# A change to a kernel

A Trainium2 kernel in Tile for eight cores. Each change is traced through the code before it is run; then its result is given, and at the end why.

## The inputs

From the reference program:

~~~python
D_MODEL = 2048
BATCH = 1
SEQ = 256
DEPTH = 1
N_META = 16
HEAD_DIM = 64
MIX_WIDTH = D_MODEL
RWKV_WIDTH = MIX_WIDTH // 2
SB_WIDTH = MIX_WIDTH - RWKV_WIDTH
RWKV_HEADS = RWKV_WIDTH // HEAD_DIM
SB_HEADS = SB_WIDTH // HEAD_DIM
DECAY_LORA = 64
ICLR_LORA = 64
GATE_LORA = 160
RWKV_COLS = 3 * RWKV_WIDTH + DECAY_LORA + ICLR_LORA + GATE_LORA
SB_COLS = 3 * SB_WIDTH
IN_COLS = RWKV_COLS + SB_COLS
D_FF = ((8 * D_MODEL // 3 + 255) // 256) * 256
CONV_WIDTH = 3
SB_BLOCK = 128
DEEPNORM_ALPHA = (2.0 * DEPTH) ** 0.25
DEEPNORM_BETA = (8.0 * DEPTH) ** -0.25
LN_EPS = 1e-5
GN_EPS = 64e-5
RMS_EPS = 1e-6
kernel_name = "hymba_rwkv7_stickbreak_deepnorm_convffn"
_first_inputs = setup_float32
_narrow_inputs = setup_float32
~~~

The reference program's inputs, by name, type and shape, before any split over the cores:

~~~text
x: bfloat16 [1, 256, 2048]
meta_tokens: bfloat16 [16, 2048]
emb_ln_g: bfloat16 [2048]
emb_ln_b: bfloat16 [2048]
w_in: bfloat16 [1, 2048, 6432]
rwkv_mu: bfloat16 [1, 3360]
rwkv_w0: bfloat16 [1, 1024]
rwkv_w2: bfloat16 [1, 64, 1024]
rwkv_a0: bfloat16 [1, 1024]
rwkv_a2: bfloat16 [1, 64, 1024]
rwkv_g2: bfloat16 [1, 160, 1024]
rwkv_k_k: bfloat16 [1, 1024]
rwkv_k_a: bfloat16 [1, 1024]
rwkv_r_k: bfloat16 [1, 16, 64]
rwkv_gn_g: bfloat16 [1, 1024]
rwkv_gn_b: bfloat16 [1, 1024]
sb_norm_g: bfloat16 [1, 1024]
w_out: bfloat16 [1, 2048, 2048]
ln1_g: bfloat16 [1, 2048]
ln1_b: bfloat16 [1, 2048]
ffn_w_up: bfloat16 [1, 2048, 11264]
ffn_conv_w: bfloat16 [1, 3, 5632]
ffn_conv_b: bfloat16 [1, 5632]
ffn_w_down: bfloat16 [1, 5632, 2048]
ln2_g: bfloat16 [1, 2048]
ln2_b: bfloat16 [1, 2048]
~~~

## The kernel

This version passes the check below. Parts that the changes do not touch are left out, as marked.

~~~python
import math
import ml_dtypes
import numpy as np
import concourse.bass as bass
import concourse.tile as tile
from concourse import mybir
AF = mybir.ActivationFunctionType
OP = mybir.AluOpType
BF = mybir.dt.bfloat16
F32 = mybir.dt.float32
GR = [list(range(8))]
T = 272
T0 = 14
N1 = T - T0
ALPHA = 2.0 ** 0.25
LAM = math.exp(-0.5)
CH = [(0, 96), (96, 192), (192, 272)]
D_FF = 5632
FF = 704
def input_shard_spec():
    A = ("core_a", "core_b", "hbm")
    return {
        "rwkv_w0": (None, A), "rwkv_a0": (None, A), "rwkv_k_k": (None, A), "rwkv_k_a": (None, A),
        "rwkv_gn_g": (None, A), "rwkv_gn_b": (None, A), "sb_norm_g": (None, A),
        "rwkv_w2": (None, None, A), "rwkv_a2": (None, None, A), "rwkv_g2": (None, None, A),
        "rwkv_r_k": (None, A, None), "w_out": (None, None, A),
        "ffn_conv_w": (None, None, A), "ffn_conv_b": (None, A), "ffn_w_down": (None, A, None),
    }
class _Consts:
    def __init__(self):
        self.cols, self.off, self.n = [], {}, 0
    def add(self, name, a):
        b = np.zeros((128, a.shape[1]), np.float32)
        b[: a.shape[0]] = a
        self.off[name] = (self.n, a.shape[1])
        self.cols.append(b)
        self.n += a.shape[1]
    def table(self):
        return np.concatenate(self.cols, axis=1)
def _consts():
    i = np.arange(128)
    c = _Consts()
    blk = (i[:, None] // 64 == i[None, :] // 64).astype(np.float32)
    c.add("blk", blk)
    c.add("cen", np.eye(128) - blk / 64)
    c.add("blk64", blk / 64)
    c.add("ntri", -(i[:, None] >= i[None, :]).astype(np.float32))
    c.add("nones", -np.ones((128, 128)))
    s = np.arange(96)
    su = (s[:, None] < s[None, :]).astype(np.float32)
    iu = (s[:, None] <= s[None, :]).astype(np.float32)
    off = lambda m: ((s[:, None] // (2 * m) == s[None, :] // (2 * m)) & (s[:, None] // m % 2 == 1) & (s[None, :] // m % 2 == 0)).astype(np.float32)
    c.add("m2", np.concatenate([-su, -off(1)], axis=1))
    c.add("m3", np.concatenate([iu, su, iu], axis=1))
    c.add("lv1t", off(1).T + np.eye(96))
    c.add("id4", np.concatenate([np.eye(96)] * 4, axis=1))
    for m in (2, 4, 8, 16, 32, 64):
        c.add("lv%d" % m, off(m) + np.eye(96))
    sel = np.zeros((128, 64))
    for p in range(128):
        for t in range(2):
            sel[p, t * 32 + 2 * (p % 16) + t] = -1
    c.add("sel", sel)
    f = _Consts()
    f.add("avg8", (i[:, None] // 8 == i[None, :] // 8) / 8.0)
    f.add("avg4", (i[:, None] % 32 == i[None, :] % 32) / 4.0)
    return c, f
HOP, SPAN = 0.18, 0.15
def _schedule(tasks, banks, start):
    names = list(tasks)
    users = {n: [] for n in names}
    readers = {}
    for n in names:
        for q in tasks[n]["needs"]:
            users[q].append(n)
        for x in tasks[n]["reads"]:
            readers.setdefault(x, set()).add(n)
    rank = {}
    def crit(n):
        if n not in rank:
            rank[n] = min(tasks[n]["cost"].values()) + tasks[n]["bias"] + max([crit(u) + HOP for u in users[n]], default=0.0)
        return rank[n]
    for n in names:
        crit(n)
    free, done, eng = dict(start), {}, {}
    slots = {t: [None] * k for t, k in banks.items()}
    nxt = {t: 0 for t in banks}
    order, left = [], set(names)
    def slot_free(tile):
        if tile is None:
            return 0.0
        r = readers[tile]
        return max(done[q] for q in r) + HOP if all(q in done for q in r) else None
    def place(n):
        t = tasks[n]
        if any(q not in done for q in t["needs"]):
            return None
        at, use, tags = t["at"], dict(nxt), []
        for x in t["opens"]:
            best = None
            for tag, k in banks.items():
                if use[tag] - nxt[tag] >= k:
                    continue
                f = slot_free(slots[tag][use[tag] % k])
                if f is not None and (best is None or f < best[0]):
                    best = (f, tag)
            if best is None:
                return None
            at = max(at, best[0])
            tags.append(best[1])
            use[best[1]] += 1
        opts = []
        for e, c in t["cost"].items():
            s = max([at, free.get(e, 0.0)] + [done[q] + (0.0 if eng[q] == e else HOP) for q in t["needs"]])
            opts.append((s + c, s, e))
        f, s, e = min(opts)
        return s, e, f, tags
    while left:
        cand = {}
        for n in sorted(left):
            p = place(n)
            if p:
                cand.setdefault(p[1], []).append((p[0], -rank[n], n, p))
        picks = []
        for e, l in cand.items():
            lo = min(l)[0]
            picks.append(min((x for x in l if x[0] <= lo + SPAN), key=lambda x: (x[1], x[0])))
        s, _, n, (s, e, f, tags) = min(picks)
        free[e], done[n], eng[n] = f, f, e
        for x, tag in zip(tasks[n]["opens"], tags):
            slots[tag][nxt[tag] % banks[tag]] = x
            nxt[tag] += 1
        left.remove(n)
        order.append((s, len(order), n, e, tags))
    return [(n, e, tags, s) for s, _, n, e, tags in sorted(order)]
def kernel(tc, ins, outs):
    _kernel(tc, ins, outs)
def _kernel(tc, ins, outs, dbg=None):
    nc = tc.nc
    V, S, G, P = nc.vector, nc.scalar, nc.gpsimd, nc.tensor
    out = outs[0]
    cb, cf = _consts()
    tab = nc.inline_tensor(cb.table().astype(ml_dtypes.bfloat16), name="ctab")
    tabf = nc.inline_tensor(cf.table().astype(np.float32), name="ftab")
    with tc.sbuf_pool(name="sb", bufs=1) as pool, tc.psum_pool(name="ps", bufs=1) as pp, tc.manual_schedule():
        def sb(name, shape, dt=BF, tag=None, bufs=None):
            if tag is None:
                return pool.tile(shape, dt, name=name)
            return pool.tile(shape, dt, name=name, tag=tag, bufs=bufs)
        def ps(shape=(128, 512), dt=F32, tag="ps"):
            return pp.tile(list(shape), dt, name=tag, tag=tag, bufs={"ps": 4, "pz": 2, "pj": 2}[tag])
        def dump(name, ap):
            if dbg is not None and name in dbg:
                nc.sync.dma_start(out=dbg[name][:], in_=ap)
        X01 = sb("X01", [128, 2, 2048], tag="xf", bufs=1)
        x0, x1 = X01[:, 0, :], X01[:, 1, :]
        nc.sync.dma_start(out=x0, in_=ins["x"][0, 0:128, :])
        nc.sync.dma_start(out=x1, in_=ins["x"][0, 128:256, :])
        xm = sb("xm", [128, 256])
        rA, rB, rC, rD = sb("rA", [32, 128]), sb("rB", [32, 128]), sb("rC", [64, 128]), sb("rD", [32, 128])
        nc.scalar.dma_start(out=xm[:], in_=ins["meta_tokens"][:, :].rearrange("t (c f) -> (t c) f", f=256))
        nc.scalar.dma_start(out=rA[0:16, :], in_=ins["emb_ln_g"][:].rearrange("(k p) -> k p", p=128))
        nc.scalar.dma_start(out=rA[16:32, :], in_=ins["emb_ln_b"][:].rearrange("(k p) -> k p", p=128))
        CF = sb("cf", [128, cf.n], F32)
        nc.sync.dma_start(out=CF[:], in_=tabf[:, :])
        pid = nc.sync.partition_id()
        pidv = nc.vector.partition_id()
        pidg = nc.gpsimd.partition_id()
        S.preload_act_table_set("natural_log_exp_and_others")
        w_in = ins["w_in"][0]
        wl = sb("wl", [128, 16, 288], tag="wl", bufs=1)
        nc.sync.dma_start(out=wl[:], in_=w_in[:, 3072:3360].rearrange("(k p) n -> p k n", p=128))
        W = {}
        Wall = sb("Wall", [128, 6, 16, 128], tag="big", bufs=1)
        CB = sb("cb", [128, cb.n])
        def loadw(n, o):
            W[n] = Wall[:, len(W)]
            nc.sync.dma_start(out=W[n], in_=w_in[:, bass.ds(pid * 128 + o, 128)].rearrange("(k p) n -> p k n", p=128))
        C = lambda n: CB[0:96 if n[0] in "ml" else 128, cb.off[n][0]: cb.off[n][0] + cb.off[n][1]]
        Cf = lambda n: CF[:, cf.off[n][0]: cf.off[n][0] + cf.off[n][1]]
        idt = sb("idt", [128, 128])
        ident = idt[:]
        G.memset(ident, 1.0)
        G.affine_select(ident, ident, [[1, 128]], OP.is_equal, 0.0, base=0, channel_multiplier=-1)
        V.memset(rB[:], 0.0)
        V.memset(rC[:], 0.0)
        V.memset(rD[:], 0.0)
        onef = sb("onef", [1, 1], F32)
        V.memset(onef[:], 1.0)
        eps = sb("eps", [128, 5], F32)
        V.memset(eps[:, 0:1], 1e-5)
        V.memset(eps[:, 1:2], 64e-5)
        V.memset(eps[:, 2:3], 1e-6)
        V.memset(eps[:, 4:5], 40.0)
        V.memset(eps[:, 3:4], 8 * math.log(2.0))
        mu = ins["rwkv_mu"]
        w2a2 = sb("w2a2", [128, 128])
        G.dma_start(out=rB[0:3, :], in_=mu[0, 0:3072].rearrange("(k c) -> k c", c=1024)[:, bass.ds(pidg * 128, 128)])
        G.dma_start(out=rB[3:5, :], in_=mu[0, 3072:3328].rearrange("(k p) -> k p", p=128))
        for r, n in ((5, "rwkv_w0"), (6, "rwkv_a0"), (7, "rwkv_k_k"), (8, "rwkv_k_a")):
            G.dma_start(out=rB[r:r + 1, :], in_=ins[n][0:1, :])
        G.dma_start(out=rB[9:10, 0:32], in_=mu[0:1, 3328:3360])
        G.dma_start(out=w2a2[0:64, :], in_=ins["rwkv_w2"][0])
        G.dma_start(out=w2a2[64:128, :], in_=ins["rwkv_a2"][0])
        nc.sync.dma_start(out=CB[:], in_=tab[:, :])
        G.memset(Wall[0:1, 0, 0, 0:1], 0.0)
        rows = [(rC[0:16, :], ins["ln1_g"][0, :].rearrange("(k p) -> k p", p=128)), (rC[16:32, :], ins["ln1_b"][0, :].rearrange("(k p) -> k p", p=128))]
# ... lines 208 to 211 left out
        rows.append((rC[55:56, 0:64], ins["ffn_conv_b"][0:1, 640:704]))
        rows.append((rC[56:58, :], ins["ln1_g"][0, bass.ds(pid * 256, 256)].rearrange("(k p) -> k p", p=128)))
        for n, o in (("k", 1024), ("r", 0), ("sq", 3360), ("sk", 4384), ("v", 2048), ("sv", 5408)):
            loadw(n, o)
# ... lines 216 to 228 left out
        def load_up():
            G.memset(wu[0:1, 0, 0:1], 0.0)
            G.memset(wu[0:1, 0, 768:769], 0.0)
            nc.sync.dma_start(out=wu[:, :, 0:704], in_=w_up[:, bass.ds(pid * FF, FF)].rearrange("(k p) n -> p k n", p=128))
            nc.sync.dma_start(out=wu[:, :, 768:1024], in_=w_up[:, bass.ds(pid * FF + D_FF, 256)].rearrange("(k p) n -> p k n", p=128))
        st = sb("st", [128, 9, 6], F32)
        mv = sb("mv", [128, 3, 2], F32)
        rstd = sb("rstd", [128, 3], F32)
        nmr = sb("nmr", [128, 3], F32)
        def rs_nm(i):
            S.activation(rstd[:, i:i + 1], mv[:, i, 1:2], AF.Ln, bias=eps[:, 0:1])
            S.activation(rstd[:, i:i + 1], rstd[:, i:i + 1], AF.Exp, scale=-0.5)
        def nrm(i, *aps):
            V.scalar_tensor_tensor(nmr[:, i:i + 1], mv[:, i, 0:1], -1.0, rstd[:, i:i + 1], OP.mult, OP.mult)
            for ap in aps:
                V.tensor_scalar(ap, ap, rstd[:, i:i + 1], nmr[:, i:i + 1], OP.mult, OP.add)
        hTf = sb("hT", [128, 16, T + 2], tag="hT", bufs=1)
        hT = hTf[:, :, 2:T + 2]
        TP = 288
# ... lines 248 to 297 left out
        KT = ((0, 3), (3, 6), (6, 9), (9, 13), (13, 16))
# ... lines 299 to 349 left out
        def allgather(dst, src, pat="R p f -> S p R f"):
            with tc.collective(replica_groups=GR, shared_outs=[dst], sems=1) as cc:
                (r,) = cc.sems
                inc = cc.remote_dma_broadcast_einops(dst, src, remote_sem=r, repeat=pat)
                cc.wait_inc(r, inc, acquire=[dst])
        def proj(a, w, lo, n, ks=range(16)):
            for k in ks:
                P.matmul(a[0:n, 0:T], lhsT=w[:, k, lo:lo + n], rhs=hT[:, k, :], start=k == 0, stop=k == 15)
            return a
        def mixa(t, a, i, n, eng):
            if eng == "act":
                S.activation(t[0:n, 0:T], a[0:n, 0:T], AF.Identity, scale=omm[0:n, i:i + 1])
            else:
                V.tensor_scalar(t[0:n, 0:T], a[0:n, 0:T], omm[0:n, i:i + 1], None, OP.mult)
        def mixb(t, a, i, n, o=None):
            o = t if o is None else o
            m = colB[0:n, i:i + 1] if i < 5 else colD[0:n, 4:5]
            V.scalar_tensor_tensor(o[0:n, 1:T], a[0:n, 0:T - 1], m, t[0:n, 1:T], OP.mult, OP.add)
# ... lines 368 to 372 left out
        VK = (0, 128, 144)
# ... lines 374 to 383 left out
        GN = ((128, 128), (256, 32))
# ... lines 385 to 416 left out
        E = sb("E", [128, 3, 97], F32)
# ... lines 418 to 431 left out
        KR = sb("KR", [128, 2, TP])
        BK = sb("BK", [128, 2, TP])
# ... lines 434 to 438 left out
        LG = sb("LG", [128, 8, 2, 34])
        LGf = LG[:].rearrange("p r a t -> p r (a t)")
        gate_cc = tc.collective(replica_groups=GR, shared_outs=[LGf], sems=1)
        gcc = gate_cc.__enter__()
        vm32 = sb("vm32", [128, T], F32)
# ... lines 444 to 446 left out
        HD = HS = (slice(0, 64), slice(64, 128))
        CS = [(0, 96), (96, 192), (192, 288)]
        LV = (2, 4, 8, 16, 32, 64)
        R3 = range(3)
        B, tasks, fns = {}, {}, {}
        def step(name, cost, needs, fn, opens=(), reads=(), at=0.0, bias=0.0):
            tasks[name] = dict(cost=cost, needs=needs.split(), at=at, opens=opens, reads=reads, bias=bias)
            fns[name] = fn
        PE, DV, AC, PO = (lambda c: {"P": c}), (lambda c: {"V": c}), (lambda c: {"S": c}), (lambda c: {"G": c})
        CP = lambda n: {"S": 0.09 + n / 1370, "V": 0.07 + n / 960}
        def copy(e, o, i):
            (S.copy if e == "S" else V.tensor_copy)(o, i)
        def proj4(key, w, j, rhs=None):
            proj(B[key], W[w], 0, 128, range(j, j + 4))
# ... lines 461 to 469 left out
        def vt_mm(e):
            for i in R3:
                P.matmul(B["vt"][:, 128 * i:128 * i + 128], lhsT=svT[:, VK[i]:VK[i] + 128], rhs=ident, start=True, stop=True)
        step("vtm", PE(0.2), "svT", vt_mm, opens=("vt",))
        step("vtc", CP(384), "vtm", lambda e: copy(e, vt[:].rearrange("p a b -> p (a b)"), B["vt"][:, 0:384]), reads=("vt",))
        def gg_mm(e):
            a = B["gg"]
            P.matmul(a[:, 0:T], lhsT=g2[:, 0, :], rhs=LG[:, :, 0, :], start=True, stop=False)
            P.matmul(a[:, 0:T], lhsT=g2[0:32, 1, :], rhs=LG[0:32, :, 1, :], start=False, stop=True)
        def g_send(e):
            inc = gcc.remote_dma_broadcast_einops(LGf, lgo[:].rearrange("p a t -> p (a t)"), remote_sem=gcc.sems[0], repeat="R p f -> S p R f")
            gcc.wait_inc(gcc.sems[0], inc, acquire=[LGf])
            gate_cc.__exit__(None, None, None)
            load_up()
# ... lines 484 to 490 left out
        def scores(a, d, st):
            P.matmul(a[:, 0:T], lhsT=kT[d, 0:128], rhs=qT[d, :], start=True, stop=False)
            P.matmul(a[:, T:T + 144], lhsT=kT[d, 128:256], rhs=qT[d, 128:T], start=False, stop=False)
            P.matmul(a[:, T + 144:W1], lhsT=kT[d, 144:272], rhs=qT[d, 256:T], start=False, stop=st)
        def mask(t):
            d = t[:, 0:2 * T].rearrange("p (a q) -> p a q", a=2)[:, :, 0:128]
            G.affine_select(d, d, [[0, 2], [1, 128]], OP.is_gt, 0.0, base=0, channel_multiplier=-1)
            l = t[:, T + 144:W1]
            G.affine_select(l, l, [[1, 16]], OP.is_gt, 0.0, base=112, channel_multiplier=-1)
            G.affine_select(l, l, [[0, 16]], OP.is_ge, 0.0, base=-112, channel_multiplier=1)
        def tri(h):
            a = B["z%d" % h]
            scores(a, HD[h], False)
            s1, s2 = s0[h][:, T:T + 144], s0[h][:, T + 144:W1]
            P.matmul(a[:, 0:T], lhsT=C("ntri"), rhs=s0[h][:, 0:T], start=False, stop=False)
            P.matmul(a[:, 128:T], lhsT=C("nones"), rhs=s1, start=False, stop=False)
            P.matmul(a[:, 256:T], lhsT=C("nones"), rhs=s2, start=False, stop=False)
            P.matmul(a[:, T:W1], lhsT=C("ntri"), rhs=s0[h][:, T:W1], start=False, stop=False)
            P.matmul(a[:, T + 128:T + 144], lhsT=C("nones"), rhs=s2, start=False, stop=True)
        def po_mm(h):
            d, po = HD[h], B["po"]
            P.matmul(po[d, 0:T], lhsT=vt[:, 0, d], rhs=A0[h][:, 0:T], start=True, stop=False)
            P.matmul(po[d, 128:T], lhsT=vt[:, 1, d], rhs=A0[h][:, T:T + 144], start=False, stop=False)
            P.matmul(po[d, 256:T], lhsT=vt[:, 2, d], rhs=A0[h][:, T + 144:W1], start=False, stop=True)
        for h in range(2):
            H = str(h)
# ... lines 517 to 520 left out
            step("smax" + H, DV(0.52), "aln" + H, lambda e, h=h: V.tensor_tensor(s0[h][:, 0:W1], B["c%d" % h][:, 0:W1], ee[h][:], OP.max), reads=("c" + H,))
            step("msk" + H, PO(0.85), "smax" + H, lambda e, h=h: mask(s0[h]))
            step("tri" + H, PE(0.75), "msk" + H, lambda e, h=h: tri(h), opens=("z" + H,))
            step("att" + H, AC(0.41), "tri" + H, lambda e, h=h: S.activation(A0[h][:, 0:W1], B["z%d" % h][:, 0:W1], AF.Exp), reads=("z" + H,))
            step("amk" + H, PO(0.85), "att" + H, lambda e, h=h: mask(A0[h]))
        step("po0", PE(0.33), "amk0 vtc", lambda e: po_mm(0), opens=("po",))
        step("po1", PE(0.33), "amk1 po0", lambda e: po_mm(1))
# ... lines 528 to 542 left out
        U = sb("U", [128, 8, 2, N1 + 2], tag="wl", bufs=1)
# ... lines 544 to 549 left out
        NX = [sb("nx%d" % c, [96, 2, 2, 96]) for c in R3]
        XT = [sb("xt%d" % c, [96, 2, 96])[:] for c in R3]
        XN = [NX[c][:, :, 1, :] for c in R3]
        GA = [sb("ga%d" % c, [96, 2, 3, 96]) for c in R3]
        TK = [sb("tk%d" % c, [96, 3 if c else 2, 128]) for c in R3]
        RH = [sb("rh%d" % c, [96, 128]) for c in R3]
        TV = sb("tv", [96, 3, 128])
        PB = {}
        def g1mm(c):
            a, b = CS[c]
            for h in range(2):
                d, pq = HS[h], B["g%d%d" % (c, h)]
                P.matmul(pq[0:96, 0:96], lhsT=BK[d, 0, a:b], rhs=KR[d, 0, a:b], start=True, stop=True)
                P.matmul(pq[0:96, 96:192], lhsT=KR[d, 0, a:b], rhs=BK[d, 0, a:b], start=True, stop=True)
        def g1id(c):
            nf = NX[c][:].rearrange("p h s t -> p (h s) t")
            if c == 0:
                V.tensor_tensor(nf, nf, C("id4")[0:96].rearrange("p (s t) -> p s t", s=4), OP.add)
            else:
                G.affine_select(nf, nf, [[0, 4], [1, 96]], OP.not_equal, 1.0, base=0, channel_multiplier=-1)
        def toks(c):
            a, b = CS[c]
            for i, x in enumerate((BK[:, 0, :], BK[:, 1, :], KR[:, 0, :])[:3 if c else 2]):
                P.matmul(B["tk%d" % c][0:96, 128 * i:128 * i + 128], lhsT=x[:, a:b], rhs=ident, start=True, stop=True)
        def tokv(e):
            for c, (a, b) in enumerate(CS):
                P.matmul(B["tv"][0:96, 128 * c:128 * c + 128], lhsT=vm[:, a:b], rhs=C("cen"), start=True, stop=True)
        def gram2(c):
            a, b = CS[c]
            for h in range(2):
                d, pq = HS[h], B["h%d%d" % (c, h)]
                P.matmul(pq[0:96, 0:96], lhsT=BK[d, 0, a:b], rhs=KR[d, 1, a:b], start=True, stop=True)
                P.matmul(pq[0:96, 96:288], lhsT=BK[d, 1, a:b], rhs=KR[d, :, a:b], start=True, stop=True)
        def pq_mm(c, li):
            for h in range(2):
                P.matmul(B["q%d" % c][0:96, h * 96:h * 96 + 96], lhsT=NX[c][:, h, 0, :], rhs=XN[c][:, h, :], start=True, stop=True)
        def pb_mask(c, li):
            PB[c] = sb("pb%d_%d" % (li, c), [96, 2, 96], BF, "pb%d" % c, 2)
            V.tensor_tensor(PB[c][:], B["q%d" % c][0:96, 0:192].rearrange("p (h t) -> p h t", h=2), C("lv%d" % LV[li]).unsqueeze(1).broadcast_to([96, 2, 96]), OP.mult)
        def pr_mm(c, li):
            pr, pb, x = B["r%d" % c], PB[c], XT[c]
            for h in range(2):
                if li < 5:
                    P.matmul(pr[0:96, h * 192:h * 192 + 96], lhsT=x[:, h, :], rhs=pb[:, h, :], start=True, stop=True)
                    P.matmul(pr[0:96, h * 192 + 96:h * 192 + 192], lhsT=pb[:, h, :], rhs=x[:, h, :], start=True, stop=True)
                else:
                    P.matmul(pr[0:96, h * 96:h * 96 + 96], lhsT=pb[:, h, :], rhs=x[:, h, :], start=True, stop=True)
        def lv_copy(e, c, li):
            pr = B["r%d" % c]
            if li < 5:
                x = sb("x%d_%d" % (li, c), [96, 2, 2, 96], BF, "xl%d" % c, 2)
                copy(e, x[:].rearrange("p h z t -> p (h z t)"), pr[0:96, 0:384])
                XN[c], XT[c] = x[:, :, 0, :], x[:, :, 1, :]
            else:
                x = sb("x%d_%d" % (li, c), [96, 2, 96])
                copy(e, x[:].rearrange("p h t -> p (h t)"), pr[0:96, 0:192])
                XT[c] = x[:]
        def rhv(c):
            for h, d in enumerate(HS):
                P.matmul(B["rh%d" % c][0:96, d], lhsT=GA[c][:, h, 1, :], rhs=TV[:, c, d], start=True, stop=True)
        step("tokv", PE(0.2), "vmB vm0", tokv, opens=("tv",))
        step("tv", CP(384), "tokv", lambda e: copy(e, TV[:].rearrange("p a b -> p (a b)"), B["tv"][0:96, 0:384]), reads=("tv",))
        for c in R3:
            D = str(c)
            step("g" + D, PE(0.2), "", lambda e, c=c: g1mm(c), opens=("g%d0" % c, "g%d1" % c))
            for h in range(2):
                step("gm%d%d" % (c, h), DV(0.27), "g" + D, lambda e, c=c, h=h: V.tensor_tensor(NX[c][:, h].rearrange("p s t -> p (s t)"), B["g%d%d" % (c, h)][0:96, 0:192], C("m2"), OP.mult), reads=("g%d%d" % (c, h),))
            step("id" + D, DV(0.27) if c == 0 else PO(0.47), "gm%d0 gm%d1" % (c, c), lambda e, c=c: g1id(c))
            step("xt" + D, DV(0.17), "id" + D, lambda e, c=c: V.tensor_tensor(XT[c], NX[c][:, :, 0, :], C("lv1t").unsqueeze(1).broadcast_to([96, 2, 96]), OP.mult))
            step("tok" + D, PE(0.2), "", lambda e, c=c: toks(c), opens=("tk" + D,))
            step("tk" + D, CP(384 if c else 256), "tok" + D, lambda e, c=c: copy(e, TK[c][:].rearrange("p a b -> p (a b)"), B["tk%d" % c][0:96, 0:384 if c else 256]), reads=("tk" + D,))
            step("gr" + D, PE(0.26), "KR1", lambda e, c=c: gram2(c), opens=("h%d0" % c, "h%d1" % c))
            for h in range(2):
                step("gn%d%d" % (c, h), DV(0.37), "gr" + D, lambda e, c=c, h=h: V.tensor_tensor(GA[c][:, h].rearrange("p s t -> p (s t)"), B["h%d%d" % (c, h)][0:96, 0:288], C("m3"), OP.mult), reads=("h%d%d" % (c, h),))
            step("rhv" + D, PE(0.07), "gn%d0 gn%d1 tv" % (c, c), lambda e, c=c: rhv(c), opens=("rh" + D,))
            step("rh" + D, CP(128), "rhv" + D, lambda e, c=c: copy(e, RH[c][:], B["rh%d" % c][0:96, 0:128]), reads=("rh" + D,))
            for li in range(6):
                L, prev = "%d%d" % (c, li), "ev%d%d" % (c, li - 1) if li else "xt" + D
                q, r = "q%s" % L, "r%s" % L
                step("pq" + L, PE(0.1), prev if li else "id" + D, lambda e, c=c, li=li, q=q: (B.__setitem__("q%d" % c, B[q]), pq_mm(c, li)), opens=(q,))
                step("pb" + L, DV(0.27), "pq" + L, lambda e, c=c, li=li: pb_mask(c, li), reads=(q,))
                step("pr" + L, PE(0.2 if li < 5 else 0.1), "pb%s %s" % (L, prev), lambda e, c=c, li=li, r=r: (B.__setitem__("r%d" % c, B[r]), pr_mm(c, li)), opens=(r,))
                step("ev" + L, CP(384 if li < 5 else 192), "pr" + L, lambda e, c=c, li=li: lv_copy(e, c, li), reads=(r,))
        bon = sb("bon", [128, T], F32)
        ysq = sb("ysq", [128, T])
        grs = sb("grs", [128, T], F32, "q2", 1)
        gt = sb("gt", [128, T], F32, "q3", 1)
        u = [sb("u%d" % c, [96, 128]) for c in R3]
        wt = [sb("wt%d" % c, [128, 96]) for c in R3]
        SS = [sb("S%d" % c, [128, 128]) for c in range(2)]
        def upre(c):
            for h, d in enumerate(HS):
                P.matmul(B["u%d" % c][0:96, d], lhsT=XT[c][:, h, :], rhs=RH[c][:, d], start=h == 0, stop=c == 0 and h == 1)
        def wmat(c):
            for h, d in enumerate(HS):
                P.matmul(B["w%d" % c][d, 0:96], lhsT=TK[c][:, 2, d], rhs=XT[c][:, h, :], start=True, stop=True)
        def ufin(e, c):
            if e == "S":
                S.mul(u[c][:], B["u%d" % c][0:96, 0:128], -1.0)
            else:
                V.tensor_scalar(u[c][:], B["u%d" % c][0:96, 0:128], -1.0, None, OP.mult)
        def spre(c):
            pS = B["S%d" % c]
            P.matmul(pS[:, 0:128], lhsT=TK[c][:, 1, :], rhs=TV[:, c, :], start=True, stop=False)
            if c:
                P.matmul(pS[:, 0:128], lhsT=ident, rhs=SS[c - 1][:], start=False, stop=False)
        def outs_(c):
            a, b = CS[c][0], min(CS[c][1], T)
            y = B["yB" if c == 2 else "yA"]
            for h, d in enumerate(HS):
                P.matmul(y[d, a:b], lhsT=TV[:, c, d], rhs=GA[c][:, h, 2, 0:b - a], start=True, stop=False)
                P.matmul(y[d, a:b], lhsT=u[c][:, d], rhs=GA[c][:, h, 0, 0:b - a], start=False, stop=c == 0)
            if c:
                P.matmul(y[:, a:b], lhsT=SS[c - 1][:], rhs=KR[:, 1, a:b], start=False, stop=True)
        for c in R3:
            D, Sp = str(c), "S%d" % (c - 1)
            step("up" + D, PE(0.17), "ev%d5 rh%d" % (c, c), lambda e, c=c: upre(c), opens=("u" + D,))
            if c:
                step("wm" + D, PE(0.16), "ev%d5 tk%d" % (c, c), lambda e, c=c: wmat(c), opens=("w" + D,))
                step("wt" + D, CP(96), "wm" + D, lambda e, c=c: copy(e, wt[c][:], B["w%d" % c][:, 0:96]), reads=("w" + D,))
                step("uS" + D, PE(0.07), "up%d wt%d %s" % (c, c, Sp), lambda e, c=c: P.matmul(B["u%d" % c][0:96, 0:128], lhsT=wt[c][:], rhs=SS[c - 1][:], start=False, stop=True))
            step("u" + D, {"S": 0.16, "V": 0.2}, ("uS" if c else "up") + D, lambda e, c=c: ufin(e, c), reads=("u" + D,))
            if c < 2:
                step("sp" + D, PE(0.13), "tk%d tv %s" % (c, Sp if c else ""), lambda e, c=c: spre(c), opens=("S" + D,))
                step("su" + D, PE(0.07), "sp%d u%d" % (c, c), lambda e, c=c: P.matmul(B["S%d" % c][:, 0:128], lhsT=TK[c][:, 0, :], rhs=u[c][:], start=False, stop=True))
                step("S" + D, DV(0.26), "su" + D, lambda e, c=c: V.scalar_tensor_tensor(SS[c][:], B["S%d" % c][:, 0:128], E[:, c, 96:97], C("blk"), OP.mult, OP.mult), reads=("S" + D,))
            step("out" + D, PE(0.36), "u%d gn%d0 gn%d1 tv KR1 %s" % (c, c, c, Sp if c else ""), lambda e, c=c: outs_(c), opens=() if c == 1 else ("yB" if c else "yA",))
        tasks["out1"]["needs"].append("out0")
        step("pbn", PE(0.14), "rk rkw", lambda e: P.matmul(B["bn"][:, 0:T], lhsT=rkw[:], rhs=rk[:], start=True, stop=True), opens=("bn",))
        step("bon0", DV(0.35), "pbn vmB vm0", lambda e: V.tensor_tensor(bon[:], B["bn"][:, 0:T], vm[:, 0:T], OP.mult), reads=("bn",))
        step("bon1", PO(0.93), "bon0 colD", lambda e: G.tensor_scalar(bon[:], bon[:], colD[:, 2:3], None, OP.add))
        step("bon2", PO(0.66), "bon1 ggc", lambda e: G.tensor_tensor(bon[:], bon[:], gg[:], OP.mult))
        for X, a, b, n in (("A", 0, 192, "out1"), ("B", 192, T, "out2")):
            y, w, lo = "y" + X, b - a, max(a, T0)
            sl, so = slice(a, b), slice(lo, b)
            step("ysq" + X, AC(0.07 + w / 1400), n, lambda e, y=y, sl=sl: S.activation(ysq[:, sl], B[y][:, sl], AF.Square), reads=(y,))
            step("gt" + X, DV(0.13 + w / 960), n + " ggc colD", lambda e, y=y, sl=sl: V.scalar_tensor_tensor(gt[:, sl], B[y][:, sl], colD[:, 1:2], gg[:, sl], OP.mult, OP.mult), reads=(y,))
            step("gpv" + X, PE(0.1), "ysq" + X, lambda e, X=X, sl=sl, w=w: P.matmul(B["gv" + X][:, 0:w], lhsT=C("blk64"), rhs=ysq[:, sl], start=True, stop=True), opens=("gv" + X,))
            step("gln" + X, AC(0.16 + w / 1400), "gpv" + X, lambda e, X=X, sl=sl, w=w: S.activation(grs[:, sl], B["gv" + X][:, 0:w], AF.Ln, bias=eps[:, 1:2]), reads=("gv" + X,))
            step("gex" + X, AC(0.11 + w / 1400), "gln" + X, lambda e, sl=sl: S.activation(grs[:, sl], grs[:, sl], AF.Exp, scale=-0.5))
            step("gy" + X, DV(0.05 + w / 960), "gt%s gex%s" % (X, X), lambda e, so=so: V.tensor_tensor(gt[:, so], gt[:, so], grs[:, so], OP.mult))
            step("yrw" + X, DV(0.05 + w / 960), "gy%s bon2" % X, lambda e, so=so, lo=lo, b=b: V.tensor_tensor(yrw[:, lo - T0:b - T0], gt[:, so], bon[:, so], OP.add))
        ES = sb("ES", [128, 2, 8, N1], tag="es", bufs=1)
        esb, erw = ES[:, 0], ES[:, 1]
        NA = 192 - T0
        e1_dst = [esb, erw[:, :, 0:NA], erw[:, :, NA:N1]]
        e1_cm = tc.collective(replica_groups=GR, shared_outs=e1_dst, sems=3)
        e1_open = []
        step("open", PO(0.1), "gsend", lambda e: e1_open.append(e1_cm.__enter__()), at=40.0, bias=10.0)
        PAT = "R p f -> S p R f"
        e1_src = [ysb[:], yrw[:, 0:NA], yrw[:, NA:N1]]
        e1_inc = {}
        ug = sb("ug", [128, 2, N1])
        def e1_send(i):
            e1_inc[i] = e1_open[0].remote_dma_broadcast_einops(e1_dst[i], e1_src[i], remote_sem=e1_open[0].sems[i], repeat=PAT)
        def wo_mm(m, ks, x, c0, c1, first=False, last=False):
            for k in ks:
                P.matmul(B["wa%d" % m][:, c0:c1], lhsT=wo[:, k, 128 * m:128 * m + 128], rhs=x[:, k % 8, c0:c1], start=first and k == ks[0], stop=last and k == ks[-1])
        for i, (src, wire) in enumerate((("ysb", 2.3), ("yrwA", 2.0), ("yrwB", 1.6))):
            step("send%d" % i, PO(0.06), "open %s%s" % (src, " send%d" % (i - 1) if i else ""), lambda e, i=i: e1_send(i))
            step("got%d" % i, {"N%d" % i: wire}, "send%d" % i, lambda e, i=i: e1_open[0].wait_inc(e1_open[0].sems[i], e1_inc[i], acquire=[e1_dst[i]]))
        for m in range(2):
            for h in range(2):
                step("wos%d%d" % (m, h), PE(0.5), "got0%s" % (" wos%d0" % m if h else ""), lambda e, m=m, h=h: wo_mm(m, range(8 + 4 * h, 12 + 4 * h), esb, 0, N1, first=h == 0), opens=() if h else ("wa%d" % m,))
            step("woA%d" % m, PE(0.6), "got1 wos%d1" % m, lambda e, m=m: wo_mm(m, range(8), erw, 0, NA))
            step("woB%d" % m, PE(0.35), "got2 woA%d" % m, lambda e, m=m: wo_mm(m, range(8), erw, NA, N1, last=True))
            step("ug%d" % m, DV(0.4), "woB%d hg%d" % (m, m), lambda e, m=m: V.scalar_tensor_tensor(ug[:, m, :], B["wa%d" % m][:, 0:N1], colC[:, 56 + m:57 + m], hg[:, m, :], OP.mult, OP.add), reads=("wa%d" % m,), bias=1.5 if m == 0 else 0.0)
        ND = 40
        def spin(e):
            P.matmul(B["dm"][:, 0:256], lhsT=ident, rhs=hTf[:].rearrange("p k t -> p (k t)")[:, 0:256], start=True, stop=True)
        for i in range(ND):
            step("dm%d" % i, PE(0.22), "dm%d" % (i - 1) if i else "", spin, opens=() if i else ("dm",), reads=("dm",) if i == ND - 1 else (), at=44.0, bias=-50.0)
        plan = _schedule(tasks, {"ps": 4, "pz": 2, "pj": 2}, {"P": 25.45, "S": 25.9, "V": 25.25, "G": 24.6})
        if dbg is not None and "plan" in dbg:
            dbg["plan"].extend(plan); raise RuntimeError("\n".join("%6.2f %s %s" % (q[3], q[1], q[0]) for q in plan))
        end = [t for n, _, _, t in plan if n == "woB0"][0]
        for name, e, tags, t_ in plan:
            if name[:2] == "dm" and t_ > end:
                continue
            for x, tag in zip(tasks[name]["opens"], tags):
                B[x] = ps(tag=tag)
            fns[name](e)
        e1_cm.__exit__(None, None, None)
        wa = [B["wa0"], B["wa1"]]
        def gather(pairs):
            with tc.collective(replica_groups=GR, shared_outs=[d for d, _, _ in pairs], sems=len(pairs)) as cc:
                incs = [cc.remote_dma_broadcast_einops(d, x, remote_sem=r, repeat=pat) for r, (d, x, pat) in zip(cc.sems, pairs)]
                for r, i, (d, _, _) in zip(cc.sems, incs, pairs):
                    cc.wait_inc(r, i, acquire=[d])
        ub, uq = sb("ub", [128, 2, N1]), sb("uq", [128, 2, N1])
        for m in range(2):
            V.scalar_tensor_tensor(ub[:, m, :], hown[:, m, :], ALPHA, wa[m][:, 0:N1], OP.mult, OP.add)
            S.activation(uq[:, m, :], ub[:, m, :], AF.Square)
        strow = sb("strow", [1, 2, 2 * N1])
        for i, t in enumerate((ub, uq)):
            a = ps()
            for m in range(2):
                P.matmul(a[0:1, 0:N1], lhsT=onesb[:, 0:1], rhs=t[:, m, :], start=m == 0, stop=m == 1)
            S.copy(strow[:, 0, i * N1:(i + 1) * N1], a[0:1, 0:N1])
            V.tensor_tensor(strow[:, 1, i * N1:(i + 1) * N1], a[0:1, 0:N1], strow[:, 0, i * N1:(i + 1) * N1], OP.subtract)
        wm = ps()
        for i in range(2):
            P.matmul(wm[:], lhsT=ident, rhs=hTf[:].rearrange("p k t -> p (k t)")[:, 0:512], start=True, stop=True)
        S8 = sb("S8", [8, 4 * N1])
        gather([(U[:, :, 0, 0:N1], ug[:, 0, :], PAT), (U[:, :, 1, 0:N1], ug[:, 1, :], PAT), (S8[:], strow[:].rearrange("p a f -> p (a f)"), "R p f -> S (R p) f")])
        G.memset(wu[0:1, 0, 1024:1025], 0.0)
        nc.sync.dma_start(out=wu[:, :, 1024:1408], in_=w_up[:, bass.ds(pid * FF + D_FF + 256, 384)].rearrange("(k p) n -> p k n", p=128))
        nc.sync.dma_start(out=wu[:, :, 704:768], in_=w_up[:, bass.ds(pid * FF + D_FF + 640, 64)].rearrange("(k p) n -> p k n", p=128))
        wd = sb("wd", [128, 6, 2048], tag="big", bufs=1)
        G.memset(wd[0:1, 0, 0:1], 0.0)
        nc.sync.dma_start(out=wd[:, 0:5, :], in_=ins["ffn_w_down"][0, 0:640, :].rearrange("(k p) n -> p k n", p=128))
        nc.sync.dma_start(out=wd[0:64, 5, :], in_=ins["ffn_w_down"][0, 640:704, :])
        bc = {}
        for n in ("ln1_g", "ln1_b", "ln2_g", "ln2_b"):
            bc[n] = sb("bc_" + n, [128, 512])
            for g in range(4):
                nc.sync.dma_start(out=bc[n][32 * g:32 * g + 32, :], in_=ins[n][0:1, 512 * g:512 * g + 512].broadcast_to([32, 512]))
        S8v = S8[:].rearrange("p (a i f) -> p a i f", a=2, i=2)
        mean, rs1, mr1 = sb("mean", [128, T], F32, "q5", 1)[:, 0:N1], sb("rs1", [128, T], F32, "q6", 1)[:, 0:N1], sb("mr1", [128, T], F32, "q7", 1)[:, 0:N1]
        def stats1():
            p1, p2 = ps(tag="pj"), ps(tag="pj")
            for i, p_ in enumerate((p1, p2)):
                for z in range(2):
                    P.matmul(p_[:, 0:N1], lhsT=onesb[0:8, :], rhs=S8v[:, z, i, :], start=z == 0, stop=z == 1)
            S.mul(mean[:], p1[:, 0:N1], 1.0 / 2048)
            S.activation(mr1[:], mean[:], AF.Square)
            V.scalar_tensor_tensor(rs1[:], p2[:, 0:N1], 1.0 / 2048, mr1[:], OP.mult, OP.subtract)
            V.tensor_scalar(rs1[:], rs1[:], 0.0, 1e-5, OP.max, OP.add)
            S.activation(rs1[:], rs1[:], AF.Ln)
            S.activation(rs1[:], rs1[:], AF.Exp, scale=-0.5)
            S.preload_act_table_set("silu_and_others")
            V.tensor_tensor(mr1[:], mean[:], rs1[:], OP.mult)
        res = sb("res", [128, 512], F32)
        uo = sb("uo", [128, 16, 32])
        ro = sb("ro", [1, 2, 4, 32], F32)
        def own():
            G.tensor_copy(uo[:], U[:].rearrange("p r m f -> p (r m) f")[:, :, bass.ds(pidg * 32 + 2, 32)])
            for g in range(4):
                G.tensor_copy(ro[:, 0, g, :], rs1[0:1, bass.ds(pidg * 32 + 2, 32)])
                G.tensor_copy(ro[:, 1, g, :], mr1[0:1, bass.ds(pidg * 32 + 2, 32)])
        def residual():
            pr = ps(tag="pz")
            for z in range(2):
                P.matmul(pr[:, z:z + 1], lhsT=ro[:, z].rearrange("p g t -> p (g t)"), rhs=onef[:], start=True, stop=True)
            rsc = sb("rsc", [128, 2], F32)
            V.tensor_copy(rsc[:, 0:1], pr[:, 0:1])
            V.tensor_scalar(rsc[:, 1:2], pr[:, 1:2], -ALPHA, None, OP.mult)
            pr = ps(tag="pz")
            for g in range(4):
                for j in range(4):
                    P.matmul(pr[32 * g:32 * g + 32, 128 * j:128 * j + 128], lhsT=uo[:, 4 * g + j, :], rhs=ident, start=True, stop=True)
            V.tensor_scalar(res[:], pr[:], rsc[:, 0:1], ALPHA, OP.mult, OP.mult)
            V.scalar_tensor_tensor(res[:], bc["ln1_g"][:], rsc[:, 1:2], res[:], OP.mult, OP.add)
            V.scalar_tensor_tensor(res[:], bc["ln1_b"][:], ALPHA, res[:], OP.mult, OP.add)
            dump("res", res[:])
        wsum = sb("wsum", [128, 6], F32)
        V.tensor_tensor(wsum[:], colC[:, 32:38], colC[:, 38:44], OP.add)
        V.tensor_tensor(wsum[:], wsum[:], colC[:, 44:50], OP.add)
        ncw = sb("ncw", [128, 18], F32)
        V.tensor_scalar(ncw[:], colC[:, 32:50], -1.0, None, OP.mult)
        cw = lambda i, t, n: ncw[0:n, 6 * i + t: 6 * i + t + 1]
        act = sb("act", [128, 6, 256])
        G.memset(act[64:128, 5, :], 0.0)
        G.memset(wd[64:128, 5, :], 0.0)
        Uk = U[:].rearrange("p r m f -> p (r m) f")
        rot = ["ps", "pz", "ps", "pj", "ps", "pz", "ps", "pj", "ps", "pz", "pj"]
        def up(t, v, a=None, o=(0, 1)):
            a = ps(tag=rot.pop(0)) if a is None else a
            for p_ in o:
                for k in range(p_, 16, 2):
                    w = wu[:, k, 128 * t + 768 * v:128 * t + 768 * v + 128]
                    P.matmul(a[:, 0:N1 + 2], lhsT=w, rhs=Uk[:, k, :], start=k == 0, stop=k == 15)
            return a
        TS = (0, 1, 2, 3, 4, 5)
        e0, e1_ = up(0, 0, o=(0,)), up(0, 1, o=(0,))
        up(0, 0, e0, (1,))
        stats1()
        up(0, 1, e1_, (1,))
        acc = {0: (e0, e1_)}
        pend = None
        def finish(t, n, vt_, sl_, pv_, vo):
            V.scalar_tensor_tensor(act[0:n, t, :], vt_, pv_[vo, N1 + 1:N1 + 2], sl_, OP.subtract, OP.mult)
        for t in TS:
            n = 64 if t == 5 else 128
            if t < 4:
                acc[t + 1] = (up(t + 1, 0), up(t + 1, 1))
            elif t == 4:
                acc[5] = (up(5, 0),) * 2
            pg_, pv_ = acc[t]
            gt_ = sb("gt%d" % t, [128, N1], F32, "fgt", 2)
            V.tensor_tensor(gt_[:], pg_[:, 0:N1], rs1[:], OP.mult)
            V.scalar_tensor_tensor(gt_[:], mr1[:], pg_[:, N1:N1 + 1], gt_[:], OP.mult, OP.subtract)
            sv_ = sb("sv%d" % t, [128, 256], F32, "fsv", 2)
            S.activation(sv_[0:n], gt_[0:n, 0:256], AF.Copy, scale=cw(0, t, n))
            cb_ = sb("cb%d" % t, [128, 1], F32)
            V.scalar_tensor_tensor(cb_[0:n], pg_[0:n, N1 + 1:N1 + 2], wsum[0:n, t:t + 1], colC[0:n, 50 + t:51 + t], OP.mult, OP.add)
            sl_ = sb("sl%d" % t, [128, 256], F32, "fsl", 2)
            if t == 5:
                vo, va, sa = slice(64, 128), gt_[64:128, 2:N1], sl_[64:128]
            else:
                vt_ = sb("vt%d" % t, [128, 256], F32, "fvt", 2)
                V.tensor_tensor(vt_[:], pv_[:, 2:N1], rs1[:, 2:N1], OP.mult)
                V.scalar_tensor_tensor(vt_[:], mr1[:, 2:N1], pv_[:, N1:N1 + 1], vt_[:], OP.mult, OP.subtract)
                vo, va, sa = slice(0, 128), vt_[:], sl_[:]
            if pend and t == 5:
                finish(*pend)
                pend = None
            V.scalar_tensor_tensor(sv_[0:n], gt_[0:n, 1:257], cw(1, t, n), sv_[0:n], OP.mult, OP.add)
            V.scalar_tensor_tensor(sv_[0:n], gt_[0:n, 2:258], cw(2, t, n), sv_[0:n], OP.mult, OP.add)
            S.activation(sa, sv_[0:n], AF.Silu, bias=cb_[0:n])
            if pend:
                finish(*pend)
            pend = (t, n, va, sa, pv_, vo)
        finish(*pend)
        dump("act", act[:])
        own()
        av = act[:].rearrange("p k (m t) -> p k t m", t=2)
        wv = wd[:].rearrange("p k (g j c) -> p k j g c", g=4, j=4)
        ss = sb("ss", [128, 512], F32)
        st2 = sb("st2", [128, 4, 6], F32)
        sel = C("sel").rearrange("p (t m) -> p t m", t=2)
        PA = sb("PA", [128, 4, 2, 512], tag="hT", bufs=1)
        RE = sb("RE", [128, 4, 2, 512], tag="es", bufs=1)
        KD = (0, 1, 2, 3, 4, 5)
        dn = {}
        def down(j, t, ks):
            if (j, t) not in dn:
                dn[j, t] = ps()
            for k in ks:
                P.matmul(dn[j, t][:], lhsT=av[:, k, t], rhs=wv[:, k, j], start=k == 0, stop=k == 5)
        def fold(j):
            rd = ps(tag="pz")
            for g in range(4):
                for t in range(2):
                    P.matmul(rd[32 * g:32 * g + 32, 0:128], lhsT=sel[:, t, :], rhs=RE[:, j, t, 128 * g:128 * g + 128], start=t == 0, stop=t == 1)
            V.tensor_tensor(ss[:, 128 * j:128 * j + 128], rd[:, 0:128], res[:, 128 * j:128 * j + 128], OP.add)
            V.bn_stats(st2[:, j, :], ss[:, 128 * j:128 * j + 128])
        for j in range(2):
            for t in range(2):
                down(j, t, KD[:4])
        for j in range(4):
            for t in range(2):
                down(j, t, KD[4:] if j < 2 else KD)
                if (j, t) == (3, 1):
                    S.copy(PA[:, j, t, 0:256], dn[j, t][:, 0:256])
                    V.tensor_copy(PA[:, j, t, 256:512], dn[j, t][:, 256:512])
                else:
                    (V.tensor_copy if t else S.copy)(PA[:, j, t, :], dn[j, t][:])
            if j == 0:
                residual()
        S.preload_act_table_set("natural_log_exp_and_others")
        with tc.collective(replica_groups=GR, shared_outs=[RE[:, j] for j in range(4)], sems=4) as cc:
            incs = [cc.remote_dma_broadcast_einops(RE[:, j], PA[:, j], remote_sem=cc.sems[j], rearrange="R (S i) t c -> S (R i) t c", sizes={"S": 8, "i": 16}) for j in range(4)]
            for j in range(4):
                cc.wait_inc(cc.sems[j], incs[j], acquire=[RE[:, j]])
        for j in range(4):
            fold(j)
        mv2 = sb("mv2", [128, 2], F32)
        V.bn_aggr(mv2[:], st2[:])
        V.scalar_tensor_tensor(mv2[:, 1:2], mv2[:, 0:1], mv2[:, 0:1], mv2[:, 1:2], OP.mult, OP.add)
        a = ps()
        P.matmul(a[:, 0:2], lhsT=Cf("avg4"), rhs=mv2[:], start=True, stop=True)
        f4 = sb("f4", [128, 4], F32)
        V.tensor_copy(f4[:, 0:2], a[:, 0:2])
        V.scalar_tensor_tensor(f4[:, 2:3], f4[:, 0:1], f4[:, 0:1], f4[:, 1:2], OP.mult, OP.subtract)
        V.tensor_scalar(f4[:, 2:3], f4[:, 2:3], -1.0, 0.0, OP.mult, OP.max)
        S.activation(f4[:, 3:4], f4[:, 2:3], AF.Ln, bias=eps[:, 0:1])
        S.activation(f4[:, 3:4], f4[:, 3:4], AF.Exp, scale=-0.5)
        yo = []
        FIN = sb("fin", [128, 2, 8, 256], tag="xf", bufs=1)
        fin = [FIN[:, i] for i in range(2)]
        for i in range(2):
            c_ = slice(256 * i, 256 * i + 256)
            yo.append(sb("yo%d" % i, [128, 256]))
            V.scalar_tensor_tensor(ss[:, c_], ss[:, c_], f4[:, 0:1], bc["ln2_g"][:, c_], OP.subtract, OP.mult)
            V.scalar_tensor_tensor(yo[i][:], ss[:, c_], f4[:, 3:4], bc["ln2_b"][:, c_], OP.mult, OP.add)
        with tc.collective(replica_groups=GR, shared_outs=fin, sems=2) as cc:
            incs = [cc.remote_dma_broadcast_einops(fin[i], yo[i][:], remote_sem=cc.sems[i], repeat=PAT) for i in range(2)]
            for i in range(2):
                cc.wait_inc(cc.sems[i], incs[i], acquire=[fin[i]])
        ov = out[0].rearrange("(r t) (g h c) -> h g t r c", r=8, g=4, h=2)
        for h in range(2):
            for g in range(4):
                (nc.sync if g % 2 else nc.scalar).dma_start(out=ov[h, g], in_=fin[h][32 * g:32 * g + 32, :, :])
~~~

## The check

Each version is built for the chip and then run in the instruction-level simulator with its race detector on. The run must end, and the outputs must be finite and agree with the reference within bounds. A version can fail by a data race, a semaphore race, a deadlock, NaN or inf, wrong values, a read of memory that it has not written, or a refusal by the build. The simulator fills memory that was never written with NaN and refuses most reads of bytes that still belong to an earlier tile. Tile gives a tile its slot at its first write; tiles of one tag take their slots in the order in which the code first writes them, while other ready work may be reordered; a deadlock over slots is found when the kernel is built.

## Change 1, to the kernel above

~~~diff
--- before.py
+++ after.py
@@ -4,6 +4,8 @@
 import concourse.bass as bass
 import concourse.tile as tile
 from concourse import mybir
+from concourse.libnrt import PhysicalAddress, logical_to_physical_core_id
+from concourse.replica_groups import get_dma_mask_from_physical
 AF = mybir.ActivationFunctionType
 OP = mybir.AluOpType
 BF = mybir.dt.bfloat16
@@ -811,6 +813,8 @@
         act = sb("act", [128, 6, 256])
         G.memset(act[64:128, 5, :], 0.0)
         G.memset(wd[64:128, 5, :], 0.0)
+        FIN = sb("fin", [128, 2, 8, 256], tag="xf", bufs=1)
+        fin = [FIN[:, i] for i in range(2)]
         Uk = U[:].rearrange("p r m f -> p (r m) f")
         rot = ["ps", "pz", "ps", "pj", "ps", "pz", "ps", "pj", "ps", "pz", "pj"]
         def up(t, v, a=None, o=(0, 1)):
@@ -863,6 +867,7 @@
         finish(*pend)
         dump("act", act[:])
         own()
+        G.memset(FIN[:], 0.0)
         av = act[:].rearrange("p k (m t) -> p k t m", t=2)
         wv = wd[:].rearrange("p k (g j c) -> p k j g c", g=4, j=4)
         ss = sb("ss", [128, 512], F32)
@@ -916,17 +921,22 @@
         S.activation(f4[:, 3:4], f4[:, 2:3], AF.Ln, bias=eps[:, 0:1])
         S.activation(f4[:, 3:4], f4[:, 3:4], AF.Exp, scale=-0.5)
         yo = []
-        FIN = sb("fin", [128, 2, 8, 256], tag="xf", bufs=1)
-        fin = [FIN[:, i] for i in range(2)]
         for i in range(2):
             c_ = slice(256 * i, 256 * i + 256)
             yo.append(sb("yo%d" % i, [128, 256]))
             V.scalar_tensor_tensor(ss[:, c_], ss[:, c_], f4[:, 0:1], bc["ln2_g"][:, c_], OP.subtract, OP.mult)
             V.scalar_tensor_tensor(yo[i][:], ss[:, c_], f4[:, 3:4], bc["ln2_b"][:, c_], OP.mult, OP.add)
         with tc.collective(replica_groups=GR, shared_outs=fin, sems=2) as cc:
-            incs = [cc.remote_dma_broadcast_einops(fin[i], yo[i][:], remote_sem=cc.sems[i], repeat=PAT) for i in range(2)]
-            for i in range(2):
-                cc.wait_inc(cc.sems[i], incs[i], acquire=[fin[i]])
+            for arm in tc.SwitchCoreId([mybir.EngineType.Pool]):
+                rank, base, node = arm.logical % 8, arm.logical - arm.logical % 8, arm.node_id_4
+                phys = [logical_to_physical_core_id(base + r, node) for r in range(8)]
+                mask = [get_dma_mask_from_physical(p, phys[0]) for p in phys]
+                to = PhysicalAddress.from_phys(phys[0], node_id=node)
+                for i in range(2):
+                    cc.remote_dma(fin[i][:, rank, :], yo[i][:], remote_sem=cc.sems[i], pid=to.pnc, routing_id=to.rid, dma_engine_mask=mask[rank])
+                if rank == 0:
+                    for i in range(2):
+                        cc.wait_inc(cc.sems[i], sum(bin(m).count("1") for m in mask), acquire=[fin[i]])
         ov = out[0].rearrange("(r t) (g h c) -> h g t r c", r=8, g=4, h=2)
         for h in range(2):
             for g in range(4):
~~~

### Trace

1. The hunks in order.
   - Imports: three names for physical core ids and DMA masks.
   - `FIN = sb("fin", [128, 2, 8, 256], tag="xf", bufs=1)` and `fin` move up to before `Uk`.
   - `G.memset(FIN[:], 0.0)` is added after `own()`. It touches 128 partitions of 4096 bf16 elements, 8 KiB each.
   - The late `FIN` and `fin` lines go.
   - The last collective loses its broadcast and its two unconditional `wait_inc` calls. It gains `for arm in tc.SwitchCoreId([mybir.EngineType.Pool])`, two `cc.remote_dma` calls per arm, and two waits under `if rank == 0`. It touches `FIN`, `yo` and `cc.sems[0..1]`.

2. Names and order of use. Is `fin` defined before each use? It is created ahead of the up-projection and used only in the memset, the collective and the output DMAs. `cc`, `yo` and `GR` are unchanged, and `PAT` is merely unused here. This closes at the moved line.

3. Slot of tag `xf`. The earlier printed user is `X01 = sb("X01", [128, 2, 2048], tag="xf", bufs=1)`, with 2*2048*2 = 8192 bytes per partition. `FIN` has 2*8*256*2 = 8192 bytes, so there is no growth. A tile takes its slot at its first write, now the memset instead of the late collective. Could the earlier write wait on something that waits on it? `X01` is loaded at the very start, and no printed line after the move reads `x0` or `x1`. Its readers lie in omitted lines before the scheduled section. From `stats1` to the end the code is printed, and no other `xf` tile appears. No cycle shows.

4. The memset as an instruction. GpSimd writes SBUF here, not PSUM, so the engine and memory are legal. Its queue neighbours are the copies in `own()` and then the last two collectives' Pool work. It writes `FIN` and shares no bytes with `uo` or `ro`.

5. Memset against arriving data on core 0. Seven peers write `fin[i][:, rank, :]` into core 0, whose memset covers the same bytes. Can a peer's data land first and then be zeroed? The collective is opened with `shared_outs=fin`, after the memset in program order. Tile tracks the write of `FIN` against the collective that declares it, and peers wait for ready signals. The same declaration must already order peers' writes against the old slot owner. No unordered pair can be shown from the printed lines.

6. Shapes. `fin[i]` is `[128, 8, 256]`, so `fin[i][:, rank, :]` is `[128, 256]`, equal to `yo[i][:]`. For rank 0 it covers elements 0 to 255 of half i, for rank 3 768 to 1023, for rank 7 1792 to 2047. The eight destinations are disjoint, and together they fill each half on the target.

7. The target. In each arm `base = arm.logical - arm.logical % 8`, `phys[0]` is the physical id of logical core `base`, and `to` is built from it. Every arm, for ranks 0, 3 and 7 alike, passes `pid=to.pnc, routing_id=to.rid`. So all sixteen transfers end on the group's first core. No transfer goes to ranks 1 to 7.

8. Semaphore count. Each sender uses `dma_engine_mask=mask[rank]`, and core 0 waits on `cc.sems[i]` for `sum(bin(m).count("1") for m in mask)`. The skill's DMA page says that participating engines each post a +1 and that an HWDGE sequencer fills up the remainder to 16. Does a masked remote DMA post exactly one per mask bit? The Trainium skill does not say, and the library is not printed. The sum runs over all eight senders' own masks, so it is consistent with one increment per chosen engine. The two halves use separate semaphores, so neither half fills the other's count.

9. The waits removed on ranks 1 to 7. Nothing increments their `cc.sems` in this collective, and they do not wait, so those ranks are not left waiting on data. Their output DMAs
   `dma_start(out=ov[h, g], in_=fin[h][32 * g:32 * g + 32, :, :])`
   still follow unconditionally. Do they read unwritten bytes? `G.memset(FIN[:], 0.0)` covers the whole tile, so they read finite zeros rather than NaN or `X01`'s bytes.

10. What each core writes out. `ov = out[0].rearrange("(r t) (g h c) -> h g t r c", r=8, g=4, h=2)` spans 8*32 = 256 rows and 4*2*256 = 2048 columns, the whole output. The loop h = 0, 1 and g = 0 to 3 issues eight DMAs on every core.
   - Core 0, h=0, g=0: rows from all eight ranks, gathered values.
   - Core 3, h=0, g=0: `fin[0][0:32, :, :]`, untouched since the memset, so 0.0.
   - Core 7, h=1, g=3: again 0.0.

   Before the change, `remote_dma_broadcast_einops` with `"R p f -> S p R f"` filled `FIN` on every core, so each core's output was complete. After it, seven of the eight cores store an output of zeros, even in the rows that they computed themselves, since rank r's `yo` goes only to core 0.

11. Is that covered by a declaration? `input_shard_spec()` concerns inputs only, and no printed line marks the output as held by the first core alone. The check says that the outputs must agree with the reference. A LayerNorm output with gains and biases is not all zeros within any useful bound. The remaining doubt is whether the comparison reads every core or only the first, which the printed text does not state.

12. Weighing. Slot, shapes, memset and semaphore separation show no fault. Mask arithmetic and a wait inside one arm rest on unseen library code and are possible refusals. The definite consequence on every schedule is a zero output on ranks 1 to 7. It comes out finite because of the memset, with no hang because those ranks do not wait. The forecast is wrong values, with a pass left possible if only core 0's copy is compared.

Verdict before the run: it gives wrong values (chance of passing: 36 in 100).

### Result

The version passed the check.

## Why change 1 passed

A near version read memory that it had not written, or went out of bounds:

~~~text
concourse.bass_interp.WorkerFailure: Worker process crashed during simulation: 2 (exit code 1), 3 (exit code 1), 4 (exit code 1), 5 (exit code 1), 6 (exit code 1), 7 (exit code 1), 8 (exit code 1)
Worker 2 raised RuntimeError: Attempt to read data for sbuf tensor fin_1665 (id: 200) accessed memory that's potentially conflicting with
- X01_102 (line 151, id: 6)
(The other workers' errors are in this exception's `raised`, and on stderr.)
~~~

From that version to this one:

~~~diff
--- before.py
+++ after.py
@@ -814,4 +814,6 @@
         G.memset(act[64:128, 5, :], 0.0)
         G.memset(wd[64:128, 5, :], 0.0)
+        FIN = sb("fin", [128, 2, 8, 256], tag="xf", bufs=1)
+        fin = [FIN[:, i] for i in range(2)]
         Uk = U[:].rearrange("p r m f -> p (r m) f")
         rot = ["ps", "pz", "ps", "pj", "ps", "pz", "ps", "pj", "ps", "pz", "pj"]
@@ -866,4 +868,5 @@
         dump("act", act[:])
         own()
+        G.memset(FIN[:], 0.0)
         av = act[:].rearrange("p k (m t) -> p k t m", t=2)
         wv = wd[:].rearrange("p k (g j c) -> p k j g c", g=4, j=4)
@@ -919,6 +922,4 @@
         S.activation(f4[:, 3:4], f4[:, 3:4], AF.Exp, scale=-0.5)
         yo = []
-        FIN = sb("fin", [128, 2, 8, 256], tag="xf", bufs=1)
-        fin = [FIN[:, i] for i in range(2)]
         for i in range(2):
             c_ = slice(256 * i, 256 * i + 256)
~~~

All eight cores run the final DMAs that read `fin[h][32 * g:32 * g + 32, :, :]`, but every push now targets `phys[0]`. On the other seven cores nothing arrives, so those reads were the likeliest break.

The near version allocated `FIN` late and had no memset. Seven workers, 2 to 8, failed; worker 2's message says reading `fin_1665` touched memory conflicting with `X01_102`, the earlier owner of tag `xf`. Worker 1, likely rank 0, which receives the pushes, is not listed. The rule comes from the check: most reads of bytes that still belong to an earlier tile are refused.

`G.memset(FIN[:], 0.0)` writes the whole tile, 8192 bytes per partition, on every core. The bytes then belong to `FIN`, and the seven cores store finite zeros. On core 0, `acquire=[fin[i]]` makes the output reads wait for the count. After the join the wait is for the largest total over the arms, and the join pads the other seven, so nothing hangs.

The pass shows that zeros on seven cores are not held against the version; the likely reading is that only the first core's output is compared. No printed line states this.

On a chip. No chip run of this version is shown, and a pass in the simulator leaves that open.

The trace in hindsight. Step 12 went wrong. Step 10 derived correctly that "seven of the eight cores store an output of zeros"; step 12 then counted this as wrong values, assuming that each core's copy is compared. Step 11 named that doubt, and step 12 still put failure first.

The printed code pointed the other way: `if rank == 0` announces the counts only in the arms of rank 0, every send goes to `to`, and the memset fills `FIN` on cores that receive nothing. That is a deliberate gather to the first core, which makes sense if its copy is the one that counts; the comparison rule itself is not printed.

Step 9 rightly found that the memset prevents the stale read. Its statement that the other ranks "do not wait", which step 12 repeats as the reason for no hang, is false: `cc.wait_inc` executes nothing by default, and a read after the join waits for the largest announced total, padded on the arms without one. The conclusion that they do not hang stands.

To carry over. When a broadcast becomes a gather to one core, check that every core that receives nothing and still reads the destination has written what it reads locally, and settle whose output copy is compared before calling the other copies wrong.
